# A change to a kernel

A Trainium2 kernel in raw Bass. Each change is traced through the code before it is run; then its result is given, and at the end why.

## The inputs

From the reference program:

~~~python
D_MODEL = 2048
BATCH = 1
SEQ = 256
DEPTH = 1
MIX_WIDTH = D_MODEL
POOL_WIDTH = MIX_WIDTH // 2
RWKV_WIDTH = MIX_WIDTH - POOL_WIDTH
POOL_WINDOWS = (2, 4, 8, 16)
N_POOL_GROUPS = len(POOL_WINDOWS)
POOL_GROUP = POOL_WIDTH // N_POOL_GROUPS
HEAD_SIZE = 64
N_RWKV_HEADS = RWKV_WIDTH // HEAD_SIZE
D_DECAY_LORA = 64
D_AAA_LORA = 64
D_MV_LORA = 32
D_GATE_LORA = 160
D_FF = 4 * D_MODEL
D_PLE = 256
NORM_EPS = 1e-6
GN_EPS = 64e-5
SHIFT_WIDTH = 3 * RWKV_WIDTH + D_DECAY_LORA + D_AAA_LORA + D_GATE_LORA
IN_WIDTH = POOL_WIDTH + SHIFT_WIDTH
GLA_HEADS = 4
GLA_DK = D_MODEL // 16
GLA_DV = D_MODEL // 8
GLA_GATE_RANK = 16
GLA_GATE_TAU = 16.0
GLA_CHUNK = 64
CONV_WIDTH = 4
NSA_HEADS = 8
NSA_KV_HEADS = 2
NSA_GROUP = NSA_HEADS // NSA_KV_HEADS
NSA_HEAD_DIM = 128
CMP_BLOCK = 32
CMP_STRIDE = 16
CMP_HIDDEN = 128
SEL_BLOCK = 64
SEL_TOPK = 16
WINDOW = 512
Q_BLOCK = 128
D_FF_2 = -(-8 * D_MODEL // (3 * 256)) * 256
EPS = 1e-6
NEG = -1e30
GLA_QK = GLA_HEADS * GLA_DK
def setup_inputs(seed=0):
    out = dict(first_inputs(seed))
    for name, value in second_inputs(seed + 1).items():
        if name != "x":
            out[name + "_2"] = value
    return out
def setup_inputs(seed=0):
    import zlib
    import numpy as np
    out = dict(_drawn_inputs(seed))
    spreads = {}
    factors = {'attn_norm': 3.089,
     'k_k': 6.054,
     'gn_g': 6.863,
     'gn_b': 6.575,
     'mlp_norm': 2.685,
     'ple_norm': 174.383,
     'attn_norm_g_2': 4.241,
     'gla_gate_w2_2': 3.24,
     'gla_gate_b_2': 64.0,
     'gla_norm_g_2': 6.719,
     'nsa_q_norm_g_2': 8.0,
     'nsa_kc_norm_g_2': 200.0,
     'nsa_ks_norm_g_2': 26.646,
     'nsa_kw_norm_g_2': 23.585,
     'cmp_k_pos_2': 8.0,
     'cmp_v_pos_2': 22.983,
     'ffn_norm_g_2': 12.669}
    for name, (base, spread) in spreads.items():
        noise = np.random.default_rng([zlib.crc32(name.encode()), seed]).standard_normal(out[name].shape)
        drawn = base * np.exp(spread * noise) if base else spread * noise
        out[name] = __import__('jax').numpy.asarray(drawn.astype(out[name].dtype))
    for name, factor in factors.items():
        out[name] = (out[name] * factor).astype(out[name].dtype)
    return out
~~~

## The kernel

This version passes the check below. Parts that the changes do not touch are left out, as marked.

~~~python
from contextlib import ExitStack
import numpy as np
import concourse.bass as bass
from concourse import mybir
F32 = mybir.dt.float32
ALU = mybir.AluOpType
ACT = mybir.ActivationFunctionType
AX = mybir.AxisListType.X
P = 128
T = 256
TT = T // P
D = 2048
KT = D // P
CW = 512
# ... lines 15 to 18 left out
HM = RW // P
C = 64
NCH = T // C
# ... lines 22 to 32 left out
def constants():
# ... lines 34 to 39 left out
    c["tri"] = np.concatenate([q < j, q <= j], 1)
# ... lines 41 to 44 left out
    c["keep"] = np.broadcast_to(np.arange(T)[None, :] % C != 0, (P, T))
    t16 = np.arange(16)
    c["invcnt"] = np.broadcast_to(
# ... lines 48 to 58 left out
def pack_constants():
    parts, at = constants(), 0
    for k, v in parts.items():
        CONST_AT[k] = (at, v.shape[1])
        at += v.shape[1]
    return np.ascontiguousarray(np.concatenate(list(parts.values()), 1))
# ... lines 65 to 72 left out
    for _n, _r in _rows:
        COL[_n] = _at
        _at += _r
    assert _at <= P * (_t + 1)
# ... lines 77 to 93 stand in the diff
def build(nc, inp, consts, out):
    ctx = ExitStack()
    places = {}
    def sbuf(name, shape, *r32_places):
        t = ctx.enter_context(nc.sbuf_tensor(name, shape, F32))
        at = nc.sbuf_base - 4 * int(np.prod(shape[1:]))
# ... lines 100 to 102 left out
    def r32(ap, early=False):
        end = ap.offset + sum((n - 1) * step for step, n in list(ap.ap)[1:])
# ... lines 105 to 107 left out
        for c, n, t in known:
            if c <= ap.offset and end < c + n:
                return bass.AP(tensor=t, offset=ap.offset - c, ap=[[n, P]] + [list(d) for d in ap.ap][1:])
    def high_of(ap, early=False):
        return r32(ap, early).bitcast(F32)
    xs = sbuf("xs", [P, TT, D])
# ... lines 114 to 130 left out
    PS = ctx.enter_context(nc.psum_tensor("PS", [P, 8, 512], F32))
    S = {n: ctx.enter_context(nc.semaphore(n)) for n in SIGNALS.split()}
# ... lines 133 to 149 left out
    def over(ap, n):
        return ap.unsqueeze(1).broadcast_to([ap.shape[0], n, ap.shape[1]])
    def along(ap, n):
        return ap.unsqueeze(len(ap.shape)).broadcast_to(list(ap.shape) + [n])
# ... lines 154 to 159 left out
    ident, tri, eye64 = con("ident"), con("tri"), con("eye64")
# ... lines 161 to 173 left out
    LO, HI = slice(0, C), slice(C, P)
    HALF = [LO, HI]
    B32 = C // 2
    EARLIER = [slice(C * e, C * e + B32) for e in range(2)]
    LATE = [slice(C * e + B32, C * e + C) for e in range(2)]
# ... lines 179 to 183 left out
    B = 27 * ZW
    tmp1, tmp2, lw, ga, kk = (area(B + 2048 * i, HM, T) for i in range(5))
    AR_AT = B + 5 * 2048
# ... lines 187 to 193 left out
    G = area(B, HM, 2, NCH, P)
# ... lines 195 to 215 left out
    def BKtok(c):
        v = area(8 * ZW + c * 1024, 1024) if c < 2 else xflat[:, 0:RW]
        return v.rearrange("p (m j) -> p m j", m=HM)
# ... lines 219 to 227 left out
    XN1 = area(B, TT, D)
# ... lines 229 to 237 left out
    RB = con("levels")[:, 0:T]
    frow = area(25088, P)[0:16]
    arow = frow
# ... lines 241 to 244 left out
    def high_home(n, i, j):
        if N_F1 <= n < N_GATE:
            c = (i or 0) * 8 + n - N_F1
            part, c = c // 8, c % 8
            at = GATE if part == F1_PARTS else DOWN if c >= 4 else STEPS1[part][c + j > 0]
        elif n >= N_F2:
            c = (i or 0) * F2_N + n - N_F2
            part, c = c // F2_N, c % F2_N
# ... lines 253 to 265 left out
    ptok = area(AR_AT + 8192, TT, 256)
    pT = area(AR_AT + 8192, 2, T)
    fing = area(8240, 4, CW)
# ... lines 269 to 322 left out
    W_final = inp["final_norm"]
# ... lines 324 to 355 left out
    def _(sp):
# ... lines 357 to 393 left out
        for t, rows in enumerate(ROWS):
# ... lines 395 to 424 left out
        sp.dma_start(waup[LO], W["w_up"]).then_inc(S["waup_loaded"], 16)
# ... lines 426 to 474 left out
    def _(pe):
# ... lines 476 to 492 left out
        def split_rows(n, g, tokens, i=None, per=2, fresh=None):
            xh, xl = tokens
            for j in range(4):
# ... lines 496 to 500 left out
                for f in range(2):
                    for k in range(8):
                        if fresh and j == 1 and f == 0 and k in (4, 6):
                            pe.wait_ge(S["x_low"], XSPLIT[fresh] + 5 + k // 2)
                        c = slice(f * P, (f + 1) * P)
# ... lines 506 to 523 left out
        def split_tokens(n, out, xh, xl, i=None, per=2, units=UNITS[4], ready=None, after=None):
            for q, j in enumerate(units):
# ... lines 526 to 529 left out
                for k in range(4):
                    for t in range(TT):
                        x, tok = 4 * q + k, slice(t * P, (t + 1) * P)
# ... lines 533 to 573 left out
        def split_kr(n):
            pe.wait_ge(S["z_copied"], n)
            for j in range(4):
# ... lines 577 to 582 left out
                for f in range(2):
                    for k in range(8):
                        c = slice(f * P, (f + 1) * P)
# ... lines 586 to 596 left out
        heads(lambda m: waup[LO, m * P:(m + 1) * P], lambda m: Z[LO, 24, 1:ZW])
# ... lines 598 to 605 left out
        pe.wait_ge(S["rkr_ready"], 1)
        pe.wait_ge(S["head_acts"], 4)
        heads(lambda m: con("headones"), lambda m: tmp1[:, m, :])
        split_kr(6)
        pe.wait_ge(S["bk_ready"], 1)
        pe.wait_ge(S["head_acts"], 5)
# ... lines 612 to 618 stand in the diff
        pe.wait_ge(S["ar_ready"], 1)
        pe.wait_ge(S["z_copied"], 7)
        def chunk_scores(m):
# ... lines 622 to 628 stand in the diff
                                   start=True, stop=True)
                    if c == NCH - 1:
                        mm.then_inc(S["score_ready"], 1)
        def pool_tile(q, half):
            u = 24 + q
# ... lines 634 to 640 stand in the diff
            for k in range(8 * half, 8 * half + 8):
                mm = three(PS[:, pool_bank(q), 0:T], (wh[:, k, :], wl[:, k, :]),
                           (woven(XH1[half][:, k - 8 * half, :]), woven(XL1[half][:, k - 8 * half, :])), k == 0, k == KT - 1, True)
            if half:
# ... lines 645 to 665 left out
        def corner_group(g, bank, rows, lhs, rhs):
            for m in range(4 * g, 4 * g + 4):
                for c in range(NCH):
                    for e in range(2):
                        at = (m % 4 * NCH + c) * B32
                        mm = pe.matmul(PS[rows[e], bank, at:at + B32], lhs(m, c, e), rhs(m, c, e), start=True, stop=True)
            return mm
        for lv in range(len(LEVELS) - 1):
# ... lines 674 to 679 stand in the diff
                inverse_group(g, INV[g], lambda h, m, c, e: G[h, m, e, c, 0:C], lambda h, m, c, e: Di[h, m, c, :])\
                    .then_inc(S["f_ready"], 1)
            pool_half(lv)
            for g in range(4):
                pe.wait_ge(S["f_masked"], 4 * lv + g + 1)
                if lv:
                    pe.wait_ge(S["dt_turned"], 4 * (lv - 1) + g + 1)
                if g >= 2:
                    pe.wait_ge(S["d_added"], 4 * lv + g - 1)
                inverse_group(g, 4 + g % 2, lambda h, m, c, e: DTi[h, m, c, :], lambda h, m, c, e: Fi[h, m, c, :])\
                    .then_inc(S["df_ready"], 1)
        for g in range(2):
            pe.wait_ge(S["d_added"], 4 * (len(LEVELS) - 2) + 2 * g + 2)
            corner_group(g, INV[g], LATE, lambda m, c, e: G[EARLIER[e], m, e, c, B32:C],
                         lambda m, c, e: Di[EARLIER[e], m, c, 0:B32]).then_inc(S["f_ready"], 1)
        pe.wait_ge(S["shifted"], 3)
# ... lines 696 to 713 left out
        def chunk_part(c):
            for m in range(HM):
                for e in range(2):
                    mm = pe.matmul(y_out(c, e, m), G[:, m, e, c, C:P], UV(c)[:, m, e, :], start=False, stop=(m == HM - 1))
            mm.then_inc(S["y_ready"], 1)
        for c in range(NCH):
# ... lines 720 to 723 left out
            for m in range(HM):
                for e in range(2):
                    mm = pe.matmul(PS[HALF[e], 0, m * C:(m + 1) * C], G[:, m, e, c, 0:C], UV(c)[:, m, e, :],
# ... lines 727 to 743 left out
            if c < NCH - 1:
                for m in range(HM):
                    for e in range(2):
                        mm = pe.matmul(PS[HALF[e], 2, m * C:(m + 1) * C], BKtok(c)[:, m, e * C:(e + 1) * C],
# ... lines 748 to 785 left out
        for c in range(4):
            if c:
                pe.wait_ge(S["sum_step"], SUM["out"] + c - 1)
            split_tokens(N_OUT + c, pair[c % 2], lambda k: XH[:, k, :], lambda k: actT[:, k, :],
                         ready=(lambda q: pe.wait_ge(S["sum_step"], 1 + q)) if c == 0 else None,
# ... lines 791 to 797 stand in the diff
                pe.transpose(PS[:, 5, 0:16], frow, ident[0:16, 0:16]).then_inc(S["side_turned"], 1)
            for c in range(4):
                if c < 2:
                    pe.wait_ge(S["sum_step"], i * 4 + (SUM["ffn1"] - 1 + c))
                else:
                    pe.wait_ge(S["ffn1_relu"], i * 4 + (c - 1))
                split_rows(N_F1 + c, c % 2, TOK["n2"], i, 8, fresh="n2" if i == c == 0 else None)
            for g in range(4):
                if g < 2:
                    pe.wait_ge(S["ffn1_relu"], i * 4 + (3 + g))
                else:
                    pe.wait_ge(S["sum_step"], i * 4 + (SUM["ffn1"] + g - 1))
                if i == F1_PARTS - 1 and g == 1:
                    pe.wait_ge(S["side_copied"], 1)
                    pe.wait_ge(S["rs_ready"], 1)
# ... lines 813 to 819 stand in the diff
            for t in range(TT):
                for k in range(2):
                    mm = pe.matmul(PS[:, 4 + t, :], pT[:, k, t * P:(t + 1) * P], pproj[:, c, k, :],
                                   start=(k == 0), stop=(k == 1))
            mm.then_inc(S["proj_ready"], 1)
# ... lines 825 to 831 left out
        for c in range(4):
            pe.wait_ge(S["sum_step"], SUM["gate"] + min(c + 3, 4))
            if c >= 2:
                pe.wait_ge(S["groups_read"], c + 3)
# ... lines 836 to 838 left out
        def half_unit(n, q):
# ... lines 840 to 843 left out
            for f in range(2):
                c = slice(f * P, (f + 1) * P)
# ... lines 846 to 852 left out
            mm.then_inc(S["w_used" if e else "half_used"], 1)
        for n in range(N_KCVC, N_GOQ):
            pe.wait_ge(S["groups_read"], 7 + n - N_KCVC)
            for q in range(8):
                half_unit(n, q)
            if n == N_KSVS:
# ... lines 859 to 862 left out
                mm.then_inc(S["low_rank"], 1)
# ... lines 864 to 867 left out
        mm.then_inc(S["low_rank"], 1)
        for t in range(TT):
            mm = pe.transpose(PS[:, 5, t * 24:t * 24 + 24], LRG[32:SWM, t * P:(t + 1) * P], ident[32:SWM, 32:SWM])
        mm.then_inc(S["low_rank"], 1)
        def gla_scores(n):
            lhs, rhs = (CV[:, 4:8, :], CV[:, 0:4, :]) if n == 0 else (WD[(n - 1) % 2],) * 2
            if n == 0:
                pe.wait_ge(S["silu_qk"], 1)
                pe.wait_ge(S["lb_in"], 1)
                pe.wait_ge(S["side_copied"], 4)
# ... lines 878 to 887 left out
        def gate_query(c, *units, between=None):
            n = N_GOQ + c
            for j in units:
                if j == 0:
                    pe.wait_ge(S["groups_read"], 10 + c)
                    pe.wait_ge(S["side_copied"], min(c + 2, 3))
# ... lines 894 to 950 left out
        pe.wait_ge(S["k_var"], 2)
# ... lines 952 to 966 left out
        pe.wait_ge(S["groups_read"], 14)
# ... lines 968 to 974 left out
        pe.wait_ge(S["side_copied"], 6)
# ... lines 976 to 978 left out
        def scores(t, s):
# ... lines 980 to 991 left out
        pe.wait_ge(S["groups_read"], 15)
        pe.wait_ge(S["nk_ready"], 2)
        pe.wait_ge(S["side_copied"], 6)
# ... lines 995 to 1007 left out
        def first_half(*qs):
            for q in qs:
# ... lines 1010 to 1023 left out
                mm.then_inc(S["w_used" if e else "half_used"], 1)
# ... lines 1025 to 1034 left out
        pe.wait_ge(S["side_copied"], 7)
# ... lines 1036 to 1125 left out
    def _(act):
# ... lines 1127 to 1131 left out
        def copy(dst, src, scale=1.0):
            return act.activation(dst, src, ACT.Copy, scale=scale)
# ... lines 1134 to 1148 left out
        def tokens_high(p, gain, c):
            banks = 2 if p == "n4" else 4
            for j in (2 * c, 2 * c + 1):
                act.wait_ge(S["norm_turned"], KT // 2 * NORMS[p] + j + 1)
                for q in range(2):
                    k = 2 * j + q
                    by = gain4[:, k:k + 1] if p == "n4" else col(gain, k)
                    ins = copy(r32(tile_of(p, TOK[p][0], k)), turned_of(p, PS[:, 8 - banks + j % banks, q * T:(q + 1) * T]), by)
                ins.then_inc(S["x_high"], 1)
# ... lines 1158 to 1160 left out
        def high(n, js, i=None, per=2, units=UNITS[4], free=False):
            for j in js:
# ... lines 1163 to 1167 left out
                copy(r32(high_home(n, i, j)), unit_at(n % 2, j)).then_inc(S["w_high"], counts(units, j))
# ... lines 1169 to 1171 left out
        for j in range(1, KT // 2, 2):
            act.wait_ge(S["norm_turned"], j + 1)
            for q in range(2):
                k = 2 * j + q
                ins = copy(halves_of(actT[:, k, :]), unwoven(PS[:, j, q * T:(q + 1) * T]), gain1[:, k:k + 1])
# ... lines 1177 to 1179 left out
        for h in range(2):
            act.wait_ge(S["n1_dve"], 6 + h)
            copy(r32(XH1[h]), XN1[:, h, :].rearrange("p (k t) -> p k t", k=8)).then_inc(S["x1_high"], 1)
        def high1(n, *js):
            for j in js:
# ... lines 1185 to 1188 left out
                copy(r32(high_at(u), True), unit_at(1, j)).then_inc(S["in_high"], 1)
        high1(1, 0, 1)
        act.wait_ge(S["side_turned"], 2)
        copy(pcol[:], PS[:, 5, 0:2 * P]).then_inc(S["z_copied"], 1)
        act.wait_ge(S["wag_shifted"], 1)
        act.activation(Z[LO, 24, 1:ZW], Z[LO, 24, 1:ZW], ACT.Tanh).then_inc(S["wa_ready"], 1)
# ... lines 1195 to 1200 left out
        def z_out(n):
            act.wait_ge(S["w_used"], used(n))
            at = (8, 12, 0, 4, 16, 20)[n - N_KRV]
            for i in range(4):
                z, mu = pair[n % 2][:, i % 2, i // 2 * T:(i // 2 + 1) * T], col("mu_shift", at + i)
                copy(Z[:, at + i, 1:ZW], z, omu[:, at + i:at + i + 1])
                ins = copy((VM if at < 16 else tmp1)[:, (at + i) % 8, :], z, mu)
# ... lines 1208 to 1218 left out
        act.wait_ge(S["shifted"], 1)
        for m in range(HM):
            copy(kk[:, m, :], zk[:, m, :], col("k_k", m))
# ... lines 1222 to 1241 left out
        act.wait_ge(S["head_sums"], 4)
        z_out(5)
        high1(6, 2)
        act.wait_ge(S["ar_ready"], 1)
# ... lines 1246 to 1262 stand in the diff
            for e in range(2):
                h = HALF[1 - e]
                ins = copy(UV(c)[h, :, e, :], PS[h, 4 + c, :].rearrange("p (m i) -> p m i", m=HM))
            ins.then_inc(S["v_placed"], 1)
# ... lines 1267 to 1271 left out
        for e in range(2):
            copy(G[HALF[e], :, e, :, 0:C], AR[HALF[e], :, :, 0:C]).then_inc(S["at_placed"], 1)
# ... lines 1274 to 1281 left out
        def mixer_high(q):
            copy(r32(XH[:, 4 * q:4 * q + 4, :]), actT[:, 4 * q:4 * q + 4, :]).then_inc(S["mixed_high"], 1)
        def pool_scaled(h):
            act.wait_ge(S["w_used"], used(N_SMALL, unit=1 + 3 * h))
            for m in range(4 * h, 4 * h + 4):
                copy(actT[:, m, :], PS[:, m // 2, m % 2 * T:(m % 2 + 1) * T], col("pool_scale", m)).then_inc(S["pool_out"], 1)
            act.wait_ge(S["pool_out"], 4 * h + 4)
            mixer_high(h)
        def gate_out(h):
            act.wait_ge(S["w_used"], used(N_SMALL, unit=2 + h))
            copy(GT[:, 4 * h:4 * h + 4, :].rearrange("p m t -> p (m t)"), banks4[:, 1024 * h:1024 * (h + 1)])\
                .then_inc(S["gate_copied"], 1)
        for c in range(NCH):
            act.wait_ge(S["u_ready"], c + 1)
            copy(UV(c)[LO, :, 0, :], PS[LO, 1, :].rearrange("p (m i) -> p m i", m=HM)).then_inc(S["u_placed0"], 1)
            if c < 3:
                pool_in(5 + c)
            if c < NCH - 1:
                act.wait_ge(S["sd_ready"], c + 1)
                copy(UV(c + 1)[LO, :, 0, :], SD[(c + 1) % 2][LO]).then_inc(S["s_placed0"], 1)
# ... lines 1302 to 1305 left out
            elif c == 2:
                group_root(0)
            if c % 2:
                t = c // 2
                act.wait_ge(S["y_ready"], c + 1)
                copy(Ytok[:, t, :].rearrange("p (m e i) -> p e m i", m=HM, e=2),
# ... lines 1312 to 1328 left out
        for i in range(F1_PARTS):
            for c in range(8):
# ... lines 1331 to 1335 left out
                if i == F1_PARTS - 1:
                    if c == 0:
                        act.wait_ge(S["side_turned"], 3)
                        copy(pT.rearrange("p k t -> p (k t)"), PS[:, 4, :]).then_inc(S["side_copied"], 1)
# ... lines 1340 to 1342 left out
                if c < 4:
                    act.wait_ge(S["w_used"], used(n, i, 8))
                    act.activation(by_half(RQ[c % 2]), out_rows(c % 2), ACT.Relu).then_inc(S["ffn1_relu"], 1)
        for c in range(4):
# ... lines 1347 to 1359 left out
            ins.then_inc(S["groups_read"], 1)
        def high_half(n, *qs):
            for q in qs:
# ... lines 1363 to 1366 left out
                elif q % 2:
                    act.wait_ge(S["w_used"], 4 * n + (q - 4) // 2 + 1)
                else:
                    act.wait_ge(S["half_used"], 4 * (n - N_KCVC) + (q - 4) // 2 + 1)
                copy(r32(HIH[q % 4]), half_at(n % 2, q)).then_inc(S["w_high"], 1)
# ... lines 1372 to 1384 left out
        def values_out(n):
            act.wait_ge(S["groups_read"], 10 + n - N_KSVS)
            for t in range(TT):
                ins = copy(halves_of(VSW[:, n - N_KSVS, t]), unwoven(pair[n % 2][:, t, T:2 * T]), rs_n4[:, t:t + 1])
            ins.then_inc(S["side_copied"], 1)
# ... lines 1390 to 1395 left out
        act.wait_ge(S["sw_loaded"], 32)
        act.wait_ge(S["zeroed"], 4)
        act.wait_ge(S["w_used"], used(N_GLA + 3))
        copy(r32(SWH), SW).then_inc(S["w_high"], 1)
# ... lines 1400 to 1414 left out
        act.wait_ge(S["low_rank"], 3)
        act.activation(gates.rearrange("p t j -> p (t j)"), PS[:, 5, 0:48], ACT.Sigmoid).then_inc(S["side_copied"], 1)
# ... lines 1417 to 1435 left out
        act.wait_ge(S["k_var"], 1)
        act.activation(RK, RK, ACT.Sqrt).then_inc(S["k_root"], 1)
        act.wait_ge(S["k_var"], 2)
        act.activation(QRS, QRS, ACT.Sqrt).then_inc(S["k_root"], 1)
        high_half(g3, 2, 3)
        def v_copy(t):
            act.wait_ge(S["gv_turned"], t + 1)
            copy(VTOK[:, t, :], PS[:, 4 + 2 * t:6 + 2 * t, :].rearrange("p b n -> p (b n)")).then_inc(S["gkv_copied"], 1)
        def o_copy(t):
            act.wait_ge(S["go_ready"], 2 * t + 2)
            copy(OT[:, t, :], PS[:, 4:6, :].rearrange("p b n -> p (b n)")).then_inc(S["o_copied"], 1)
        act.wait_ge(S["gk_turned"], 1)
        copy(KTOK.rearrange("p t h d -> p (t h d)"), PS[:, 6:8, :].rearrange("p b n -> p (b n)")).then_inc(S["gkv_copied"], 1)
# ... lines 1449 to 1453 left out
        for i in range(2):
            copy(XC[i][:, :, 30:31], PS[:, 2, i * CB:(i + 1) * CB].unsqueeze(2)).then_inc(S["side_copied"], 1)
# ... lines 1456 to 1460 left out
        def high_first(*qs):
            for q in qs:
# ... lines 1463 to 1471 left out
                else:
                    act.wait_ge(S["half_used"], 4 * (N_CMP - N_KCVC) + (q - 4) // 2 + 1)
                copy(r32(HIO[q % 4]), half_at(n % 2, q % 8)).then_inc(S["w_high"], 1)
        def exps(t, *kinds):
            for s in kinds:
                act.wait_ge(S["max_ready"], SOFTMAX.index((t, s)) + 1)
# ... lines 1478 to 1480 left out
                ins.then_inc(S["exp_done"], 1)
        def attention_high(t, kv):
            k = 8 + kv * GRP
            copy(r32(XH2[:, k:k + GRP, t * P:(t + 1) * P]), PS[:, kv, :].rearrange("p (h t) -> p h t", h=GRP))\
                .then_inc(S["att_high"], 1)
        act.wait_ge(S["groups_read"], 15)
# ... lines 1487 to 1491 left out
        for i in range(4):
            act.wait_ge(S["on_read"], i + 1)
            copy(r32(XH2[:, 2 * i:2 * i + 2, :]), actT[:, 2 * i:2 * i + 2, :]).then_inc(S["gla_high"], 1)
# ... lines 1495 to 1503 left out
        copy(VCMP.rearrange("p v d -> p (v d)"), PS[0:NB, 3, P:P + KVH * DH]).then_inc(S["side_copied"], 1)
# ... lines 1505 to 1507 left out
        act.wait_ge(S["k_var"], 3)
        act.activation(KCSQ, KCSQ, ACT.Sqrt).then_inc(S["k_root"], 1)
# ... lines 1510 to 1563 left out
    def _(v):
        steps = [0]
        def link(ins):
            steps[0] += 1
            ins.then_inc(S["dve_step"], 1)
            v.wait_ge(S["dve_step"], steps[0])
# ... lines 1570 to 1580 left out
        def copy_rows(n, rows=RB):
            v.wait_ge(S["rb_turned"], n)
            link(v.tensor_copy(halves_of(rows), unwoven(PS[:, 4, 0:T])) if n == 1 else v.tensor_copy(rows, PS[:, 4, 0:T]))
        def times_rows(dst, src, rows=RB):
            by = rows[0:dst.shape[0]]
            for n in reversed(dst.shape[1:-1]):
                by = by.unsqueeze(1).broadcast_to([by.shape[0], n] + list(by.shape[1:]))
            return v.tensor_tensor(dst, src, by, ALU.mult)
        def times_rows_apart(dst, src):
            n = dst.shape[1]
            by = halves_of(RB[0:dst.shape[0]]).unsqueeze(1).broadcast_to([dst.shape[0], n, 2, P])
            return v.tensor_tensor(dst.rearrange("p b (h i) -> p b h i", h=2), src.rearrange("p b (i h) -> p b h i", h=2), by, ALU.mult)
        def tokens_low(p, gain, c):
            banks = 2 if p == "n4" else 4
            th, tl = TOK[p]
            for j in (2 * c, 2 * c + 1):
                v.wait_ge(S["x_high"], XSPLIT[p] + j + 1)
                for q in range(2):
                    k = 2 * j + q
                    by = gain4[:, k:k + 1] if p == "n4" else col(gain, k)
                    src = turned_of(p, PS[:, 8 - banks + j % banks, q * T:(q + 1) * T])
                    ins = v.scalar_tensor_tensor(r32(tile_of(p, tl, k)), src, by, high_of(tile_of(p, th, k)),
# ... lines 1603 to 1609 left out
        def add_out(w, g, at, by=None):
            v.wait_ge(S["w_used"], w)
            if by is None:
                r = xs[:, :, at].rearrange("p t (h i) -> p t h i", h=2)
                ins = v.tensor_tensor(r, pair[g].rearrange("p t (i h) -> p t h i", h=2), r, ALU.add)
            else:
                for t in range(TT):
                    r = halves_of(xs[:, t, at])
                    ins = v.scalar_tensor_tensor(r, unwoven(pair[g][:, t]), by[:, t:t + 1], r, ALU.mult, ALU.add)
            ins.then_inc(S["sum_step"], 1)
        def columns(c):
            return slice(CW * c, CW * (c + 1))
# ... lines 1622 to 1633 left out
        link(root("n1", v.tensor_scalar(ms, ss, 1.0 / D, EPS, ALU.mult, ALU.add), rs))
# ... lines 1635 to 1637 left out
        for h in range(2):
            v.tensor_tensor(XN1[:, h, :].rearrange("p (k t) -> p k t", k=8), actT[:, 8 * h:8 * h + 8, :], over(RB1, 8),
# ... lines 1640 to 1656 left out
        by = woven(RB1).unsqueeze(1).broadcast_to([P, 2, P, 2])
        v.tensor_tensor(Z[:, 24:26, 1:ZW].rearrange("p b (i h) -> p b i h", h=2),
                        half(0)[:, 0:2, :].rearrange("p b (h i) -> p b i h", h=2), by, ALU.mult)
# ... lines 1660 to 1669 left out
        def shift(q, moved, m0=0, n=HM):
            z = Z[:, 8 * q + m0:8 * q + m0 + n, 2:ZW]
            return v.tensor_tensor(z, z, moved[:, m0:m0 + n, 0:T - 1], ALU.add)
# ... lines 1673 to 1676 left out
        shift(1, VM).then_inc(S["shifted"], 1)
# ... lines 1678 to 1683 left out
        def reciprocals(m0, n):
            return v.reciprocal(tmp1[:, m0:m0 + n], tmp1[:, m0:m0 + n])
# ... lines 1686 to 1712 left out
        ins.then_inc(S["rkr_ready"], 1)
        low1(6, 0)
        v.tensor_tensor(ga, kk, ga, ALU.mult)
        v.wait_ge(S["rkr_ready"], 1)
        def chunks(a):
            return a.rearrange("p m (c j) -> p m c j", c=NCH)
        v.tensor_tensor(AR[:, :, :, C:P], chunks(zr), chunks(lw), ALU.mult).then_inc(S["ar_ready"], 1)
        low1(6, 1)
        v.wait_ge(S["ar_ready"], 1)
# ... lines 1722 to 1727 left out
        ins.then_inc(S["bk_ready"], 1)
        low1(6, 3)
        v.wait_ge(S["z_copied"], 7)
        shift(2, tmp1, 0, 4).then_inc(S["shifted"], 1)
        low1(7, 0)
        def block_turn(g):
            return v.transpose(Di[:, 2 * g:2 * g + 2].rearrange("p m c j -> p (m c j)"),
                               DTi[:, 2 * g:2 * g + 2].rearrange("p m c j -> p (m c j)"))
# ... lines 1736 to 1748 stand in the diff
            v.tensor_tensor(DTi[HALF[e], m], scores[HALF[e], :, 0:C], over(con("level1")[HALF[e]], NCH), ALU.mult)\
                .then_inc(S["score_masked"], 1)
            if e:
                v.wait_ge(S["score_masked"], g + 1)
                ins = v.tensor_tensor(DTi[:, m], DTi[:, m], over(eye64, NCH), ALU.add)
                if m % 2:
                    ins.then_inc(S["dt_ready"], 1)
            if g == 1:
                v.wait_ge(S["z_copied"], 8)
                shift(2, tmp1, 4, 4).then_inc(S["shifted"], 1)
                low1(7, 1)
# ... lines 1760 to 1765 stand in the diff
            return PS[:, b, :].rearrange("p (q j) -> p q j", q=8)
        def block_added(lv, g):
            v.wait_ge(S["df_ready"], 4 * lv + g + 1)
            v.tensor_tensor(eight(Di, g), bank8(4 + g % 2), eight(Di, g), ALU.add).then_inc(S["d_added"], 1)
        def block_turned(lv, g):
            v.wait_ge(S["d_added"], 4 * lv + g + 1)
            block_turn_back(g).then_inc(S["dt_turned"], 1)
        def corners(a, g, rows, columns):
            return a[rows, 4 * g:4 * g + 4, :, columns].rearrange("p m c j -> p (m c) j")
        def bank16(b, rows):
            return PS[rows, b, :].rearrange("p (q j) -> p q j", q=16)
        v.wait_ge(S["bonus_done"], 1)
        for lv in range(len(LEVELS) - 1):
            mask = con("levels")[:, lv * C:(lv + 1) * C]
            for g in range(4):
                v.wait_ge(S["f_ready"], 4 * lv + g + 1)
# ... lines 1782 to 1789 stand in the diff
            block_added(lv, 2)
            block_turned(lv, 1)
            block_added(lv, 3)
            block_turned(lv, 2)
            block_turned(lv, 3)
        for g in range(2):
            v.wait_ge(S["f_ready"], 4 * (len(LEVELS) - 1) + g + 1)
            for e in range(2):
                v.tensor_copy(corners(Fi, g, LATE[e], slice(0, B32)), bank16(INV[g], LATE[e])).then_inc(S["f_masked"], 1)
        low1(8, 1)
        for g in range(2):
            v.wait_ge(S["corner_ready"], g + 1)
            for e in range(2):
                v.tensor_copy(corners(DTi, g, EARLIER[e], slice(B32, C)), bank16(INV[2 + g], EARLIER[e]))\
# ... lines 1804 to 1823 left out
        for c in range(NCH):
# ... lines 1825 to 1830 left out
            elif c == 2:
# ... lines 1832 to 1853 left out
        for t in range(TT):
            v.wait_ge(S["yn_turned"], t + 1)
            tok = slice(t * P, (t + 1) * P)
# ... lines 1857 to 1861 left out
        for h in range(2):
            x = slice(8 + 4 * h, 12 + 4 * h)
# ... lines 1864 to 1867 left out
        for c in range(4):
# ... lines 1869 to 1872 left out
            add_out(used(N_OUT + c), c % 2, columns(c))
        for i in range(F1_PARTS):
            for c in range(8):
# ... lines 1876 to 1888 left out
                if 1 <= c <= 4:
                    v.wait_ge(S["ffn1_high"], i * 4 + c)
                    tiles = slice(4 * (c - 1), 4 * c)
                    v.tensor_tensor(r32(actT[:, tiles]), RQ[(c - 1) % 2], high_of(XD[:, tiles]), ALU.subtract).then_inc(S["ffn1_low"], 1)
                low(n + 1, (0, 1, 2), i, 8)
# ... lines 1894 to 1900 stand in the diff
            v.tensor_tensor(r, r, over(fing[:, c], TT), ALU.mult).then_inc(S["chunk_scaled"], 1)
        for c in range(4):
            n, r = N_GATE + c, xs[:, :, columns(c)]
            low(n, (3,))
# ... lines 1905 to 1910 left out
            v.wait_ge(S["groups_read"], c + 1)
            v.wait_ge(S["proj_ready"], c + 1)
# ... lines 1913 to 1919 left out
        def conv(m0):
            for w in range(4):
                for m in range(m0, m0 + 4):
# ... lines 1923 to 1930 left out
        def group_out(c):
# ... lines 1932 to 1936 left out
            ins.then_inc(S["groups_read"], 1)
            v.wait_ge(S["groups_read"], 5 + c)
            return conv(4 * c)
        for c in range(4):
            n = N_GLA + c
            low(n, (3,))
            if c == 0:
# ... lines 1944 to 1951 left out
                link(root("scaled", v.tensor_scalar(ms, scaled_ss, 1.0 / D, EPS, ALU.mult, ALU.add), rs_n4))
# ... lines 1953 to 1958 left out
            elif c < 3:
# ... lines 1960 to 1966 left out
        def keys_out(n):
# ... lines 1968 to 1974 left out
            ins.then_inc(S["groups_read"], 1)
# ... lines 1976 to 1991 left out
        def add_scores(*levels):
            for n in levels:
# ... lines 1994 to 1996 left out
                mask = over(glamask[:, (n - 1) % (len(GLA_HALF) + 1), :], 8)
# ... lines 1998 to 2002 left out
        def gate_query(c):
# ... lines 2004 to 2009 left out
            ins.then_inc(S["groups_read"], 1)
# ... lines 2011 to 2031 left out
        v.wait_ge(S["low_rank"], 1)
        times_rows_apart(LRG[0:SWM].unsqueeze(1), PS[0:SWM, 4:5, 0:T]).then_inc(S["lr_ready"], 1)
# ... lines 2034 to 2036 left out
        v.wait_ge(S["low_rank"], 2)
# ... lines 2038 to 2083 left out
        ins.then_inc(S["k_var"], 1)
        v.wait_ge(S["k_sums"], 2)
        v.tensor_scalar(QRS.rearrange("p t h -> p (t h)"), PS[:, 6, 0:TT * NH], 1.0 / DH, EPS, ALU.mult, ALU.add)\
            .then_inc(S["k_var"], 1)
        low_half(g3, 2)
        v.wait_ge(S["k_root"], 1)
# ... lines 2090 to 2100 left out
        v.wait_ge(S["k_root"], 2)
# ... lines 2102 to 2145 left out
        def maxima(t, *kinds):
            for s in kinds:
# ... lines 2148 to 2150 left out
                v.tensor_scalar(MX[:, t, s, :], MX[:, t, s, :], -1.0, None, ALU.mult).then_inc(S["max_ready"], 1)
        def probs(t, s):
            a = PCM[:, t] if s == 2 else PSW[t][:, s]
            v.wait_ge(S["exp_done"], SOFTMAX.index((t, s)) + 1)
# ... lines 2155 to 2159 left out
            v.tensor_tensor(a, a, along(WT[:, t, s, :], a.shape[2]), ALU.mult).then_inc(S["prob_ready"], 1)
# ... lines 2161 to 2169 left out
        def attention_low(t, kv):
            v.wait_ge(S["att_high"], t * KVH + kv + 1)
# ... lines 2172 to 2184 left out
        def mixed_low(i):
            v.wait_ge(S["gla_high"], i + 1)
            x = slice(2 * i, 2 * i + 2)
# ... lines 2188 to 2201 left out
        v.wait_ge(S["side_copied"], 7)
# ... lines 2203 to 2208 left out
        v.tensor_scalar(KCSQ, PS[:, 3, 480:480 + 2 * NB], 1.0 / DH, EPS, ALU.mult, ALU.add).then_inc(S["k_var"], 1)
        low_first(5)
        probs(0, 0)
        v.wait_ge(S["k_root"], 3)
# ... lines 2213 to 2245 left out
        for c in range(4):
# ... lines 2247 to 2250 left out
            elif c == 2:
                low(N_F2, (0, 1))
            add_out(4 * N_REST2 + 2 * c + 2, c % 2, columns(c))
        low(N_F2, (2,))
        def ffn2_part(n0, groups, muls, i=None, last=False):
# ... lines 2256 to 2258 left out
            for c, (units, after) in enumerate(zip(plan, plan[1:])):
# ... lines 2260 to 2265 left out
                if c % 2 == 0 and 2 <= c <= 2 * groups:
                    m = c // 2 - 1
                    v.wait_ge(S["ffn2_high"], at(muls + m + 1))
                    tiles = slice(4 * m, 4 * m + 4)
# ... lines 2270 to 2277 left out
                elif c < 2 * groups:
# ... lines 2279 to 2281 left out
                elif c >= 2 * groups:
                    g = c - 2 * groups
                    add_out(used(n, i, F2_N), g % 2, columns(g), rs_n5)
# ... lines 2285 to 2288 left out
    def _(pool):
# ... lines 2290 to 2301 left out
        pool.wait_ge(S["shifted"], 3)
# ... lines 2303 to 2308 left out
        ins.then_inc(S["bonus_done"], 1)
        for m in range(HM):
# ... lines 2311 to 2314 left out
                dst = PB[k % 2]
                link(pool.tensor_tensor(dst[:, 16:PW], src[:, 16:PW], src[:, 16 - 2 ** k:PW - 2 ** k], ALU.add))
                src = dst
            pool.tensor_tensor(src[:, 16:32], src[:, 16:32], con("invcnt")[:, 16 * g:16 * g + 16], ALU.mult)
            link(pool.tensor_scalar(src[:, 32:PW], src[:, 32:PW], 0.5 ** (g + 1), None, ALU.mult))
# ... lines 2320 to 2327 stand in the diff
                r = RQ[c % 2]
                pool.tensor_tensor(r32(XD[:, 4 * c:4 * c + 4]), r, r, ALU.mult)
                pool.tensor_tensor(r, r, r, ALU.mult).then_inc(S["ffn1_high"], 1)
# ... lines 2331 to 2339 stand in the diff
        pool.wait_ge(S["w_used"], used(N_GLA - 1))
        pool.memset(ZG[:, :, 0:3], 0.0).then_inc(S["zeroed"], 1)
        pool.memset(SW[:, :, 16:32], 0.0).then_inc(S["zeroed"], 1)
        pool.wait_ge(S["rb_turned"], 2)
        pool.dma_start(GW2, W["gla_gate_w2_2"]).then_inc(S["gw2_loaded"], 16)
        pool.wait_ge(S["low_rank"], 1)
# ... lines 2346 to 2348 left out
        pool.wait_ge(S["groups_read"], 11)
        pool.tensor_tensor(KSQ, NK[:, 4:8, :], NK[:, 4:8, :], ALU.mult).then_inc(S["nsq_ready"], 1)
        pool.wait_ge(S["groups_read"], 13)
# ... lines 2352 to 2363 left out
        one = con("ones")[:, 0:1].unsqueeze(2).broadcast_to([P, 4, T])
# ... lines 2365 to 2378 left out
def kernel(**inputs):
# ... lines 2380 to 2383 left out
    for name in INPUTS:
        a = np.ascontiguousarray(inputs[name])
        arrays[f"in_{name}"] = a
        aps[name] = nc.dram_tensor(f"in_{name}", a.shape, mybir.dt.from_np(a.dtype), kind="ExternalInput").ap()
    arrays["in_constants"] = pack_constants()
    consts = nc.dram_tensor("in_constants", arrays["in_constants"].shape, F32, kind="ExternalInput").ap()
    out = nc.dram_tensor("out_y", (1, T, D), F32, kind="ExternalOutput").ap()
# ... lines 2391 to 2393 left out
~~~

## The check

Each version is built for the chip and then run in the instruction-level simulator with its race detector on. The run must end, and the outputs must be finite and agree with the reference within bounds. A version can fail by a data race, a semaphore race, a deadlock, NaN or inf, wrong values, a read of memory that it has not written, or a refusal by the build. The simulator fills memory that was never written with NaN and refuses most reads of bytes that still belong to an earlier tile.

## Change 1, to the kernel above

~~~diff
--- before.py
+++ after.py
@@ -77,17 +77,17 @@
 SIGNALS = """
     w_used const_loaded zeroed rows_loaded norm_turned waup_loaded gup_loaded y_ready x_loaded sum_step
     out_stored w_low x_low rms_placed side_turned z_copied x1_low in_low head_sums wa_ready kk_squared head_acts
-    rkr_ready bk_ready bk_copied bk_turned ar_ready score_masked score_ready dt_ready d_ready d_added
+    rkr_ready bk_ready bk_copied bk_turned ar_ready score_masked score_copied bk_taken score_ready dt_ready d_ready d_added
     dt_turned f_ready f_masked df_ready corner_ready corner_placed shifted v_turned v_placed at_placed s_placed0 s_placed1
     zc_ready zc_copied u_ready u_placed0 u_placed1 s_ready pool_ready y_copied gate_copied yn_ready yn_turned
-    ffn1_relu ffn1_low ptok_loaded side_copied pproj_loaded proj_ready groups_read half_used sw_loaded low_rank
+    ffn1_relu ffn1_low ple_loaded side_copied proj_ready groups_read half_used sw_loaded low_rank
     gw2_loaded silu_qk lb_in level_ready gsc_masked gsc_ready gv_turned gkv_copied gsc_summed gs_step o_copied
     go_ready gs_ready gqk_ready gk_turned gv_ready pos_loaded xc_ready on_ready on_turned nsq_ready k_sums
     hid_ready cmp_ready nk_ready on_read sc_read sc_ready kc_squared cs_read cs_ready att_out pt_copied
     prob_ready pt_ready pt_used gla_low ffn2_silu ffn2_mul ffn2_low act_step norm_mean norm_root
     w_high x0_loaded x1_loaded n1_dve n1_act x1_high in_high wag_shifted lc_ready sd_ready gn_var gn_root
     pool_out mixed_high mixed conv_done la_soft gd_ready gexp_ready level_diff level_exp gout_ready
-    k_var k_root gla_high max_ready exp_done att_high dve_step x_high bonus_done ffn1_high fing_loaded
+    k_var k_root gla_high max_ready exp_done att_high dve_step x_high bonus_done ffn1_high
     wag_loaded0 wag_loaded1 glamask_loaded ffn2_high pool_step w_loaded0 w_loaded1 w_loaded2 w_loaded3
     chunk_summed chunk_scaled rs_ready rb_turned ffn2_scaled lr_ready
 """
@@ -612,7 +612,7 @@
         for g in range(2 * (NCH - 1)):
             c, m0 = g // 2, g % 2 * 4
             if g >= 4:
-                pe.wait_ge(S["bk_copied"], g - 3)
+                pe.wait_ge(S["bk_copied" if g % 2 else "bk_taken"], (g - 2) // 2)
             for m in range(4):
                 mm = pe.transpose(PS[:, 4 + g % 4, m * P:(m + 1) * P], BK[:, m0 + m, c, :], ident)
             mm.then_inc(S["bk_turned"], 1)
@@ -622,7 +622,8 @@
             if m == 1:
                 pe.wait_ge(S["z_copied"], 8)
             if m >= 2:
-                pe.wait_ge(S["score_masked"], 2 * m - 2)
+                pe.wait_ge(S["score_masked"], 2 * m - 3)
+                pe.wait_ge(S["score_copied"], m - 1)
             for c in range(NCH):
                 for e in range(2):
                     mm = pe.matmul(PS[:, (2 * m + e + 2) % 4, c * P:(c + 1) * P], BK[HALF[e], m, c, :], AR[HALF[e], m, c, :],
@@ -634,7 +635,8 @@
             if half == 0:
                 pe.wait_ge(S["in_low"], u + 1)
                 if q < 2:
-                    pe.wait_ge(S["bk_copied"], 2 * (NCH - 1))
+                    pe.wait_ge(S["bk_taken"], NCH - 1)
+                    pe.wait_ge(S["bk_copied"], NCH - 1)
                 elif q != 5:
                     pe.wait_ge(S["z_copied"], 7 + q if q < 5 else 8 + q)
             wh, wl = (a.rearrange("p (k n) -> p k n", k=KT) for a in (high_at(u), unit_at(1, q % 4)))
@@ -674,6 +676,7 @@
             for g in range(4):
                 if lv == 0:
                     pe.wait_ge(S["score_masked"], 2 * HM - 3 + g)
+                    pe.wait_ge(S["score_copied"], 2 * g + 2)
                     pe.wait_ge(S["d_ready"], g + 1)
                 else:
                     pe.wait_ge(S["d_added"], 4 * (lv - 1) + g + 1)
@@ -791,7 +794,7 @@
                          after={0: lambda: turn("n2", c - 1)} if c else None)
         for i in range(F1_PARTS):
             if i == F1_PARTS - 1:
-                pe.wait_ge(S["ptok_loaded"], 32)
+                pe.wait_ge(S["ple_loaded"], 32)
                 for t in range(TT):
                     for k in range(2):
                         pe.transpose(PS[:, 4, k * T + t * P:k * T + (t + 1) * P], ptok[:, t, k * P:(k + 1) * P], ident)
@@ -813,7 +816,7 @@
                 split_tokens(N_F1 + 4 + g, pair[g % 2], lambda k: XD[:, k, :], lambda k: actT[:, k, :], i, 8,
                              ready=(lambda q: pe.wait_ge(S["ffn1_low"], i * 4 + (q + 1))) if g == 0 else None,
                              after={0: lambda: turn("n3", g - 1)} if i == F1_PARTS - 1 and g else None)
-        pe.wait_ge(S["pproj_loaded"], 32)
+        pe.wait_ge(S["ple_loaded"], 64)
         def project(c):
             pe.wait_ge(S["x_low"], XSPLIT["n3"] + 8)
             pe.wait_ge(S["sum_step"], SUM["gate"] + c)
@@ -1246,17 +1249,28 @@
         copy(kk.rearrange("p m t -> p (m t)"), banks4).then_inc(S["head_acts"], 1)
         high1(6, 3)
         high1(7, 0)
-        for g in range(2 * (NCH - 1)):
-            c, m0 = g // 2, g % 2 * 4
+        for g in range(1, 2 * (NCH - 1), 2):
             act.wait_ge(S["bk_turned"], g + 1)
-            copy(BKtok(c)[:, m0:m0 + 4, :], PS[:, 4 + g % 4, :].rearrange("p (m j) -> p m j", m=4)).then_inc(S["bk_copied"], 1)
+            copy(BKtok(g // 2)[:, 4:8, :], PS[:, 4 + g % 4, :].rearrange("p (m j) -> p m j", m=4)).then_inc(S["bk_copied"], 1)
+        def score_out(m):
+            if m < 2:
+                act.wait_ge(S["shifted"], 2 + m)
+            act.wait_ge(S["score_ready"], 2 * m + 2)
+            copy(G[:, m, 1], PS[:, (2 * m + 3) % 4, :].rearrange("p (c j) -> p c j", c=NCH)).then_inc(S["score_copied"], 1)
         def pool_in(q):
             act.wait_ge(S["w_used"], used(N_POOL + q // 4, unit=q % 4 + 1))
             copy(ZP[:, q, 16:PW], PS[:, pool_bank(q), 0:T]).then_inc(S["z_copied"], 1)
         z_out(6)
+        score_out(0)
         high1(7, 1)
+        for m in range(1, 4):
+            score_out(m)
         pool_in(0)
+        score_out(4)
+        score_out(5)
         high1(7, 2)
+        score_out(6)
+        score_out(7)
         pool_in(1)
         def place_v(c):
             act.wait_ge(S["v_turned"], c + 1)
@@ -1736,13 +1750,20 @@
         def block_turn_back(g):
             return v.transpose(DTi[:, 2 * g:2 * g + 2].rearrange("p m c j -> p (m c j)"),
                                Di[:, 2 * g:2 * g + 2].rearrange("p m c j -> p (m c j)"))
+        for c in range(NCH - 1):
+            v.wait_ge(S["bk_turned"], 2 * c + 1)
+            v.tensor_copy(BKtok(c)[:, 0:4, :], PS[:, 4 + 2 * c % 4, :].rearrange("p (m j) -> p m j", m=4)).then_inc(S["bk_taken"], 1)
         for g in range(2 * HM):
             m, e = g // 2, g % 2
             if g in (0, 2):
                 v.wait_ge(S["shifted"], 2 + g // 2)
-            v.wait_ge(S["score_ready"], g + 1)
-            scores = PS[:, (g + 2) % 4, :].rearrange("p (c j) -> p c j", c=NCH)
-            v.tensor_tensor(G[:, m, e], scores, over(tri, NCH), ALU.mult)
+            if e == 0:
+                v.wait_ge(S["score_ready"], g + 1)
+                scores = PS[:, (g + 2) % 4, :].rearrange("p (c j) -> p c j", c=NCH)
+                v.tensor_tensor(G[:, m, e], scores, over(tri, NCH), ALU.mult)
+            else:
+                v.wait_ge(S["score_copied"], m + 1)
+                scores = G[:, m, e]
             if g >= 10 and g % 2 == 0:
                 v.wait_ge(S["dt_ready"], g // 2 - 4)
                 block_turn(g // 2 - 5).then_inc(S["d_ready"], 1)
@@ -1760,6 +1781,10 @@
         v.wait_ge(S["dt_ready"], 4)
         block_turn(3).then_inc(S["d_ready"], 1)
         low1(7, 2)
+        def mask_copied(rows, columns):
+            part = G[rows, :, 1, :, columns]
+            by = tri[rows, columns].unsqueeze(1).unsqueeze(1).broadcast_to(list(part.shape))
+            v.tensor_tensor(part, part, by, ALU.mult)
         def eight(a, g):
             return a[:, 2 * g:2 * g + 2].rearrange("p m c j -> p (m c) j")
         def bank8(b):
@@ -1782,8 +1807,12 @@
                 v.tensor_tensor(eight(Fi, g), bank8(INV[g]), over(mask, 8), ALU.mult).then_inc(S["f_masked"], 1)
             if lv == 0:
                 low1(7, 3)
+            elif lv == 1:
+                mask_copied(slice(0, P), slice(C, P))
             elif lv == 2:
                 low1(8, 0)
+            else:
+                mask_copied(LO, slice(0, C))
             block_added(lv, 0)
             block_added(lv, 1)
             block_turned(lv, 0)
@@ -1894,7 +1923,7 @@
                 if c >= 4:
                     add_out(used(n, i, 8), c % 2, columns(c - 4), rs_sq)
         def scale_residual(c):
-            v.wait_ge(S["fing_loaded"], 16)
+            v.wait_ge(S["ple_loaded"], 80)
             v.wait_ge(S["norm_turned"], KT // 2 * NORMS["n4"] + 2 * c + 2)
             v.wait_ge(S["chunk_summed"], SUMMED["n3"] + 2 * c + 2)
             r = xs[:, :, columns(c)]
@@ -2320,8 +2349,8 @@
             link(pool.tensor_tensor(ZP[:, m, 16:PW], src[:, 16:PW], ZP[:, m, 16:PW], ALU.subtract))
         pool.tensor_copy(PB[0][:, 0:1], PB[1][:, 0:1]).then_inc(S["pool_ready"], 1)
         pool.wait_ge(S["sum_step"], 2)
-        pool.dma_start(ptok, inp["p"][0, 0].rearrange("(t p) d -> p t d", p=P)).then_inc(S["ptok_loaded"], 16)
-        pool.dma_start(frow, W_final.rearrange("(k p) -> k p", p=P)).then_inc(S["ptok_loaded"], 16)
+        pool.dma_start(ptok, inp["p"][0, 0].rearrange("(t p) d -> p t d", p=P)).then_inc(S["ple_loaded"], 16)
+        pool.dma_start(frow, W_final.rearrange("(k p) -> k p", p=P)).then_inc(S["ple_loaded"], 16)
         for i in range(F1_PARTS):
             for c in range(4):
                 pool.wait_ge(S["ffn1_relu"], i * 4 + (c + 1))
@@ -2331,9 +2360,9 @@
         pool.wait_ge(S["ffn1_low"], 4 * F1_PARTS)
         for k in range(2):
             pool.dma_start(pproj[:, :, k, :], W["w_ple_proj"][k * P:(k + 1) * P].rearrange("p (c n) -> p c n", n=CW))\
-                .then_inc(S["pproj_loaded"], 16)
+                .then_inc(S["ple_loaded"], 16)
         pool.wait_ge(S["proj_ready"], 2)
-        pool.dma_start(fing.rearrange("p c n -> p (c n)"), W_final.unsqueeze(0).broadcast_to([P, D])).then_inc(S["fing_loaded"], 16)
+        pool.dma_start(fing.rearrange("p c n -> p (c n)"), W_final.unsqueeze(0).broadcast_to([P, D])).then_inc(S["ple_loaded"], 16)
         pool.wait_ge(S["proj_ready"], 4)
         pool.dma_start(SW[:, :, 0:16], wcols("w_in_2", 2048, 16)).then_inc(S["sw_loaded"], 16)
         pool.dma_start(SW[:, :, 32:SWM], wcols("w_in_2", 5648, 24)).then_inc(S["sw_loaded"], 16)
~~~

### Trace

1. Hunks in order.
- SIGNALS: adds `score_copied`, `bk_taken` and `ple_loaded`; removes `ptok_loaded`, `pproj_loaded` and `fing_loaded`. The semaphore count is unchanged.
- PE transposes of `BK`: bank-reuse waits split over two semaphores (banks 4 to 7).
- `chunk_scores`: bank-reuse waits for banks 0 to 3.
- `pool_tile`: waits for the BK copies.
- Level 0 inverse: an extra `score_copied` wait.
- PE `ple_loaded` at 32, then at 64.
- ACT: copies odd BK groups only; new `score_out(m)` copies raw e=1 scores into `G[:, m, 1]`, placed among `high1` and `pool_in`.
- DVE: copies even BK groups; e=1 scores come from `G`; `mask_copied` runs at lv 1 and lv 3.
- DVE waits 80 on `ple_loaded`; Pool DMAs increment it.

2. BK transposes. PE writes g=0..5 to banks 4,5,6,7,4,5. g=4 waits `bk_taken` >= (4-2)//2 = 1, the DVE copy of g=0 from bank 4. g=5 waits `bk_copied` >= 3//2 = 1, the ACT copy of g=1 from bank 5. DVE uses `4 + 2 * c % 4`, which is 4 + ((2c)%4) = 4,6,4, waiting 1,3,5. ACT takes g=1,3,5 from banks 5,7,5, waiting 2,4,6. Both write disjoint halves of `BKtok`. No bank has two engines at once.

3. Does any BK consumer miss one half? `pool_tile` for q<2 waits `bk_taken` 3 and `bk_copied` 3, which are the totals, so PE has seen both before the later `BKtok(c)` matmuls. DVE as a new writer of the Z area and `xflat`: the writes follow `bk_turned`, hence `bk_ready`, hence DVE's earlier work. ACT's earlier read of `zk` fed the kk chain that DVE consumed. Whether a left-out line still waits for `bk_copied` at 6 cannot be told; no printed line does.

4. Score banks. `chunk_scores(m)` writes banks (2m+2)%4 and (2m+3)%4. At m=2 these are banks 2 and 3, used by m=0. Bank 2 is read by DVE at g=0, and `score_masked` >= 1 covers it. Bank 3 is read by ACT, and `score_copied` >= 1 covers it. At m=7: `score_masked` >= 11 is g=10 (m=5, e=0), and `score_copied` >= 6 is m=5. Both are right. `score_out` waits `score_ready` 2m+2, the e=1 increment of pair m. DVE waits 2m+1 for e=0. ACT and DVE read different banks.

5. Does ACT overwrite live data with `G`? `G` starts at `B` with 1024 floats per m, over `tmp1`, `tmp2`, `lw` and `ga`. `G[:, 0, 1]` covers `tmp1[2:4]`, read by the shift that gives `shifted` 2. `G[:, 1, 1]` covers `tmp1[6:8]`, read by the shift at g==1 that gives `shifted` 3. `score_out` waits 2+m for m<2. For m>=2, the score needed `ar_ready` and `bk_ready` on PE, after the printed DVE read of `lw`. Closed by those waits.

6. Deadlock at the start? DVE at g=1 waits `score_copied` 1. ACT runs `z_out(6)`, then `score_out(0)`, which needs `shifted` 2 (before the DVE loop) and PE's first scores. DVE then waits `z_copied` 8, already given by `z_out(6)`, and raises `shifted` to 3. `low1(7, 1)` follows `high1(7, 1)`, which ACT issues before `score_out(1)`. No cycle.

7. Deadlock in the middle? `score_out(4)` stands behind `pool_in(0)`, which needs the second half of pool tile 0 from PE. `chunk_scores(6)` needs `score_copied` 5, that is `score_out(4)`. So PE must issue `pool_tile(0, 1)` before `chunk_scores(6)`. The interleaving (lines 645 to 665) is left out, so this rests on unseen lines. Tile 2 cannot stand among the scores: its `in_low` comes from `low1(7, 2)`, after the DVE score loop. `score_out(7)` precedes `pool_in(1)`, so tile 1 adds no such constraint.

8. Is raw `G` at e=1 used before it is masked? DTi takes `G[HI, m, 1, :, 0:C]` times `level1`, whose mask removes what `tri` would. For e=1 the HI rows are the block being inverted, and LO rows are the other one. The level products read that unmasked HI block times `Di`, which is block-diagonal with exact zeros from `level1` plus `eye64`. F in block (a,b) uses only N's block (a,b), and the `levels` mask then keeps blocks strictly below the diagonal (reading its purpose from the doubling), so the stray upper part is multiplied by zero. It is also finite, as the same PSUM values were formerly multiplied by `tri`'s zeros.

9. The corner product reads rows 0..31 of the block against columns `B32:C`; there q<j always, so the mask is one. Afterwards ACT overwrites `G[HALF[e], :, e, :, 0:C]` with AR, so the HI block never needs `tri`. What does need it: columns C:P on all rows (lv 1) and LO columns 0:C (the else branch). `RB` takes T=256 columns of `levels`, or four levels of 64, consistent with lv 0..3, so the else branch is lv 3.

10. Do readers follow the masks? The lv 3 mask stands before `block_added(3, 0)`. The PE waits `d_added` 14 and 16 before the corners, and the printed `chunk_part` reading columns C:P comes later still. The Trainium skill's PSUM page calls the VectorE queue strict FIFO, and the increment is on a later DVE instruction. PE's concurrent inverse reads touch only HALF[e] rows, columns 0:C, disjoint from both masked regions.

11. Legality of `mask_copied`: shape [P,8,4,64] against `tri` broadcast to the same; three free dims, as in the AR product `chunks(zr)` times `chunks(lw)`. Both inputs start at partition 0. DTi's new SBUF pair starts at 64 on both inputs for e=1, so the Trainium skill's VectorE two-quadrant hazard does not arise.

12. Level 0 waits: group g reads m=2g and 2g+1, and `score_copied` 2g+2 covers them. `score_masked` 13+g covers the last four score groups, banks 2,3,0,1; for e=1 the DVE had itself waited `score_copied` 7 or 8, so ACT's read of the bank is ordered too. `INV` itself is left out.

13. Can `ple_loaded` 32 be met by the wrong DMA? pproj is issued after `ffn1_low` 4*F1_PARTS, which needs last-part relus, which need PE matmuls issued after its wait for 32. fing is issued after `proj_ready` 2, which PE gives after its wait for 64. Counts: 32, 64, 80. No increment can stand in for another.

14. No fault follows from the printed lines. The riskiest new access is ACT's raw `G[:, m, 1]`, closed by the level masks and by the lv 3 mask ahead of `d_added` 14. The remaining doubt is PE's unseen interleaving of pool tiles against `score_out(4)`, and after that any unseen wait on `bk_copied`. The forecast is a pass.

Verdict before the run: it passes the check (chance of passing: 73 in 100).

### Result

The version passed the check. It also gave the right result on a Trainium2 chip.

## Why change 1 passed

A near version failed with a data race:

~~~text
PsumBankConflict: PSUM bank conflict (core 0): Activation READ(PS) and the earlier DVE READ(PS) both use PSUM bank 3, partitions 64-95, and nothing orders them: the earlier instruction is DVE instruction #102 and engine Activation is only synchronized with DVE instructions through #97.
Prior Instruction I-19929 : DVE TensorTensor wait:S[score_ready]>=2 out=[dt.float32@arena_set+1721115:[[26560, 64], [1, 256]]] in=[dt.float32@PS_set+263680:[[4096, 64], [128, 4], [1, 64]], dt.float32@cst_set+102848:[[1596, 64], [0, 4], [1, 64]]] op=AluOpType.mult  update:S[score_masked]++1
[cut]
~~~

From that version to this one:

~~~diff
--- before.py
+++ after.py
@@ -623,5 +623,5 @@
                 pe.wait_ge(S["z_copied"], 8)
             if m >= 2:
-                pe.wait_ge(S["score_masked"], 2 * m - 2)
+                pe.wait_ge(S["score_masked"], 2 * m - 3)
                 pe.wait_ge(S["score_copied"], m - 1)
             for c in range(NCH):
@@ -1758,8 +1758,11 @@
             if g in (0, 2):
                 v.wait_ge(S["shifted"], 2 + g // 2)
-            v.wait_ge(S["score_ready"], g + 1)
-            scores = PS[:, (g + 2) % 4, :].rearrange("p (c j) -> p c j", c=NCH)
             if e == 0:
+                v.wait_ge(S["score_ready"], g + 1)
+                scores = PS[:, (g + 2) % 4, :].rearrange("p (c j) -> p c j", c=NCH)
                 v.tensor_tensor(G[:, m, e], scores, over(tri, NCH), ALU.mult)
+            else:
+                v.wait_ge(S["score_copied"], m + 1)
+                scores = G[:, m, e]
             if g >= 10 and g % 2 == 0:
                 v.wait_ge(S["dt_ready"], g // 2 - 4)
~~~

The rule, from the message and the Trainium skill's PSUM page: two engines must not access one PSUM bank in the same partitions unordered, reads against reads included.

The riskiest place is the e=1 score bank. `score_out(m)` has ACT read bank (2m+3)%4, which is 3 or 1, on all rows. DVE still needs those scores for `DTi`. It now waits `v.wait_ge(S["score_copied"], m + 1)` and takes `scores = G[:, m, e]` from SBUF, so its PSUM reads in this loop are e=0 only, banks 2 and 0.

The near version made DVE wait `score_ready` and read `PS` for e=1 too. Its message fits: wait `score_ready`>=2, bank 3 ((1+2)%4, m=0), rows from 64. ACT's `score_out(0)` waits the same `score_ready` 2, which orders neither read against the other; ACT was ordered with DVE only through #97, not #102.

With DVE off the odd banks, PE may reuse them on `score_copied` m-1, and `score_masked` 2m-3 is exactly the e=0 read of pair m-2. The near version's 2m-2 also counted the e=1 read; it ordered PE with DVE, not ACT with DVE.

The trace in hindsight. Step 4 decided it: "ACT and DVE read different banks", with the waits recounted right (m=7: 11 and 6). Step 12 adds that DVE itself waits `score_copied` 7 or 8 before its last two e=1 increments of `score_masked`.



Steps 3, 6 and 7 rested partly on left-out lines: an unseen `bk_copied` wait, the `z_copied` increments, and the pool tile order. Step 5 leans on unprinted reads of `tmp2` and `ga`. Steps 8 to 10 infer the `levels` masks and the rows `inverse_group` reads. The pass settles the deadlock doubt of step 7 and any wait for six `bk_copied`. The matching outputs support the masking; the order of the unseen reads is known only as far as the race detector saw no fault.

To carry over. When one engine starts copying a PSUM bank that another engine also reads in the same 32-partition quadrant, check that the second reads the SBUF copy after the copy's semaphore, or is otherwise ordered with it; a shared producer's semaphore orders neither reader against the other.
